# Deeper ring of transposed-key buffers for the sample scoring loop, with two of its slots borrowed from idle tensors

A Trainium2 kernel in raw Bass, reviewed for correctness before it was run.

## The reference

~~~python
import math, functools
import jax, jax.numpy as jnp
from jax import lax
import numpy as np
D_MODEL = 1024
BATCH = 1
SEQ = 256
DEPTH = 1
DEC_BATCH = 8
DEC_SEQ = 1
PAST_LEN = 1024
PAGE_SIZE = 128
N_HEADS_A = 8
HEAD_DIM_A = 64
MOBA_BLOCK = 256
MOBA_TOPK = 3
N_HEADS_B = 4
HEAD_DIM_B = 64
V_DIM_B = 2 * HEAD_DIM_B
WIDTH_A = N_HEADS_A * HEAD_DIM_A
WIDTH_B = N_HEADS_B * 2 * HEAD_DIM_B
D_IN = 3 * WIDTH_A + 3 * WIDTH_B + 2 * D_MODEL
D_FF = 2816
N_MOD = 9
Q_BLOCK = 128
RMS_EPS = 1e-6
kernel_name = "hybrid_moba_diffattn_macaron_step"
def rms_norm(x, g):
    xf = x.astype(jnp.float32)
    y = xf * lax.rsqrt(jnp.mean(xf * xf, axis=-1, keepdims=True) + RMS_EPS)
    return (y * g.astype(jnp.float32)).astype(x.dtype)
def swiglu(h, w_gate, w_up, w_down):
    return (jax.nn.silu(h @ w_gate) * (h @ w_up)) @ w_down
def alibi_slopes(n_heads):
    return jnp.asarray([2.0 ** (-8.0 * (i + 1) / n_heads) for i in range(n_heads)], dtype=jnp.float32)
def lambda_init(layer):
    return 0.8 - 0.6 * math.exp(-0.3 * layer)
def moba_select(q, q_pos, k_means):
    H, Q, _ = q.shape
    nb = k_means.shape[1]
    q_blk = q_pos // MOBA_BLOCK
    score = jnp.einsum("hqd,hnd->hqn", q, k_means, preferred_element_type=jnp.float32)
    fully_past = jnp.arange(nb, dtype=jnp.int32)[None, :] < q_blk[:, None]
    score = jnp.where(fully_past[None], score, -jnp.inf)
    n_top = min(MOBA_TOPK, nb)
    _, top = lax.top_k(score, n_top)
    top_valid = jnp.arange(n_top, dtype=jnp.int32)[None, :] < q_blk[:, None]
    idx = jnp.concatenate([top.astype(jnp.int32),
                           jnp.broadcast_to(q_blk[None, :, None], (H, Q, 1))], axis=-1)
    valid = jnp.concatenate([jnp.broadcast_to(top_valid[None], (H, Q, n_top)),
                             jnp.ones((H, Q, 1), dtype=bool)], axis=-1)
    return idx, valid
def moba_attend(q, q_pos, k_sel, v_sel, key_pos, valid, slopes):
    H, Q, J, BS = key_pos.shape
    s = jnp.einsum("hqd,hqjkd->hqjk", q, k_sel, preferred_element_type=jnp.float32) * (q.shape[-1] ** -0.5)
    dist = (q_pos[None, :, None, None] - key_pos).astype(jnp.float32)
    s = s - slopes[:, None, None, None] * dist
    mask = valid[..., None] & (key_pos <= q_pos[None, :, None, None])
    s = jnp.where(mask, s, -jnp.inf)
    p = jax.nn.softmax(s.reshape(H, Q, J * BS), axis=-1).reshape(H, Q, J, BS)
    out = jnp.einsum("hqjk,hqjkd->hqd", p, v_sel.astype(jnp.float32))
    return out.astype(q.dtype)
def moba_prompt(q, k, v):
    B, S, H, DH = q.shape
    nb = -(-S // MOBA_BLOCK)
    pad = nb * MOBA_BLOCK - S
    padw = ((0, 0), (0, pad), (0, 0), (0, 0))
    kb = jnp.pad(k, padw).reshape(B, nb, MOBA_BLOCK, H, DH).transpose(0, 3, 1, 2, 4)
    vb = jnp.pad(v, padw).reshape(B, nb, MOBA_BLOCK, H, DH).transpose(0, 3, 1, 2, 4)
    k_means = jnp.mean(kb.astype(jnp.float32), axis=3)
    qh = q.transpose(0, 2, 1, 3)
    n_chunks = S // Q_BLOCK
    heads = jnp.arange(H, dtype=jnp.int32)[:, None, None]
    slopes = alibi_slopes(H)
    def one_block(i):
        b = i // n_chunks
        start = (i % n_chunks) * Q_BLOCK
        qc = lax.dynamic_slice_in_dim(qh[b], start, Q_BLOCK, axis=1)
        pos = start + jnp.arange(Q_BLOCK, dtype=jnp.int32)
        idx, valid = moba_select(qc, pos, k_means[b])
        key_pos = idx[..., None] * MOBA_BLOCK + jnp.arange(MOBA_BLOCK, dtype=jnp.int32)
        return moba_attend(qc, pos, kb[b, heads, idx], vb[b, heads, idx], key_pos, valid, slopes)
    out = lax.map(one_block, jnp.arange(B * n_chunks, dtype=jnp.int32))
    return out.reshape(B, n_chunks, H, Q_BLOCK, DH).transpose(0, 1, 3, 2, 4).reshape(B, S, H, DH)
def moba_sample(q, k_new, v_new, k_pool, v_pool, layer, page_table):
    DB, T, H, DH = q.shape
    n_pages = page_table.shape[1]
    past = n_pages * PAGE_SIZE
    nb = -(-(past + T) // MOBA_BLOCK)
    pad = nb * MOBA_BLOCK - past - T
    heads = jnp.arange(H, dtype=jnp.int32)[:, None, None]
    slopes = alibi_slopes(H)
    pos = past + jnp.arange(T, dtype=jnp.int32)
    def one_seq(q_s, k_s, v_s, pt):
        k_past = k_pool[layer, pt].reshape(past, H, DH)
        k_full = jnp.concatenate([k_past, k_s.astype(k_past.dtype),
                                  jnp.zeros((pad, H, DH), k_past.dtype)], axis=0)
        kb = k_full.reshape(nb, MOBA_BLOCK, H, DH).transpose(2, 0, 1, 3)
        k_means = jnp.mean(kb.astype(jnp.float32), axis=2)
        qh = q_s.transpose(1, 0, 2)
        idx, valid = moba_select(qh, pos, k_means)
        key_pos = idx[..., None] * MOBA_BLOCK + jnp.arange(MOBA_BLOCK, dtype=jnp.int32)
        k_sel = kb[heads, idx]
        in_past = key_pos < past
        page = pt[jnp.clip(key_pos // PAGE_SIZE, 0, n_pages - 1)]
        head_b = jnp.broadcast_to(heads[..., None], key_pos.shape)
        v_past = v_pool[layer, page, key_pos % PAGE_SIZE, head_b]
        v_cur = v_s[jnp.clip(key_pos - past, 0, T - 1), head_b]
        v_sel = jnp.where(in_past[..., None], v_past, v_cur.astype(v_past.dtype))
        return moba_attend(qh, pos, k_sel, v_sel, key_pos, valid, slopes)
    out = jax.vmap(one_seq)(q, k_new, v_new, page_table)
    return out.transpose(0, 2, 1, 3).astype(q.dtype)
def diff_attend(q, q_pos, k, v, key_pos, lam, slopes):
    s = jnp.einsum("bhcqd,bhckd->bhcqk", q, k, preferred_element_type=jnp.float32) * (q.shape[-1] ** -0.5)
    dist = (q_pos[:, None] - key_pos[None, :]).astype(jnp.float32)
    s = s - slopes[None, :, None, None, None] * dist
    s = jnp.where(key_pos[None, :] <= q_pos[:, None], s, -jnp.inf)
    p = jax.nn.softmax(s, axis=-1)
    w = p[:, :, 0] - lam * p[:, :, 1]
    return jnp.einsum("bhqk,bhkd->bhqd", w, v.astype(jnp.float32)).astype(q.dtype)
def diff_prompt(q, k, v, lam):
    B, S, H = q.shape[:3]
    qh = q.transpose(0, 2, 3, 1, 4)
    kh = k.transpose(0, 2, 3, 1, 4)
    vh = v.transpose(0, 2, 1, 3)
    key_pos = jnp.arange(S, dtype=jnp.int32)
    slopes = alibi_slopes(H)
    n_chunks = S // Q_BLOCK
    def one_block(c):
        start = c * Q_BLOCK
        qc = lax.dynamic_slice_in_dim(qh, start, Q_BLOCK, axis=3)
        pos = start + jnp.arange(Q_BLOCK, dtype=jnp.int32)
        return diff_attend(qc, pos, kh, vh, key_pos, lam, slopes)
    out = lax.map(one_block, jnp.arange(n_chunks, dtype=jnp.int32))
    return out.transpose(1, 0, 3, 2, 4).reshape(B, S, H, V_DIM_B)
def diff_sample(q, k_new, v_new, k_pool, v_pool, layer, page_table, lam):
    DB, T, H = q.shape[:3]
    past = page_table.shape[1] * PAGE_SIZE
    k_past = k_pool[layer, page_table].reshape(DB, past, H, 2, HEAD_DIM_B)
    v_past = v_pool[layer, page_table].reshape(DB, past, H, V_DIM_B)
    k_all = jnp.concatenate([k_past, k_new.astype(k_past.dtype)], axis=1)
    v_all = jnp.concatenate([v_past, v_new.astype(v_past.dtype)], axis=1)
    pos = past + jnp.arange(T, dtype=jnp.int32)
    key_pos = jnp.arange(past + T, dtype=jnp.int32)
    out = diff_attend(q.transpose(0, 2, 3, 1, 4), pos, k_all.transpose(0, 2, 3, 1, 4),
                      v_all.transpose(0, 2, 1, 3), key_pos, lam, alibi_slopes(H))
    return out.transpose(0, 2, 1, 3).astype(q.dtype)
def prompt_attend(q_a, k_a, v_a, q_b, k_b, v_b, lam):
    return moba_prompt(q_a, k_a, v_a), diff_prompt(q_b, k_b, v_b, lam)
def sample_attend(q_a, k_a, v_a, q_b, k_b, v_b, lam, k_moba_pool, v_moba_pool,
                  k_diff_pool, v_diff_pool, page_table, layer):
    o_a = moba_sample(q_a, k_a, v_a, k_moba_pool, v_moba_pool, layer, page_table)
    o_b = diff_sample(q_b, k_b, v_b, k_diff_pool, v_diff_pool, layer, page_table, lam)
    return o_a, o_b
def decoder_layer(x, c, lp, lam_init, attend):
    B, T, _ = x.shape
    mod = (jax.nn.silu(c) @ lp["w_ada"] + lp["b_ada"]).reshape(B, 1, N_MOD, D_MODEL)
    sh1, sc1, g1, sh2, sc2, g2, sh3, sc3, g3 = [mod[:, :, i] for i in range(N_MOD)]
    h = rms_norm(x, lp["norm_ffn1"]) * (1.0 + sc1) + sh1
    x = x + 0.5 * g1 * swiglu(h, lp["ffn1_w_gate"], lp["ffn1_w_up"], lp["ffn1_w_down"])
    h = rms_norm(x, lp["norm_mix"]) * (1.0 + sc2) + sh2
    proj = h @ lp["w_in"]
    cuts = [WIDTH_A, 2 * WIDTH_A, 3 * WIDTH_A, 3 * WIDTH_A + WIDTH_B,
            3 * WIDTH_A + 2 * WIDTH_B, 3 * WIDTH_A + 3 * WIDTH_B, 3 * WIDTH_A + 3 * WIDTH_B + D_MODEL]
    q_a, k_a, v_a, q_b, k_b, v_b, g_a, g_b = jnp.split(proj, cuts, axis=-1)
    q_a = rms_norm(q_a.reshape(B, T, N_HEADS_A, HEAD_DIM_A), lp["qn_moba"])
    k_a = rms_norm(k_a.reshape(B, T, N_HEADS_A, HEAD_DIM_A), lp["kn_moba"])
    v_a = v_a.reshape(B, T, N_HEADS_A, HEAD_DIM_A)
    q_b = rms_norm(q_b.reshape(B, T, N_HEADS_B, 2, HEAD_DIM_B), lp["qn_diff"])
    k_b = rms_norm(k_b.reshape(B, T, N_HEADS_B, 2, HEAD_DIM_B), lp["kn_diff"])
    v_b = v_b.reshape(B, T, N_HEADS_B, V_DIM_B)
    lam = (jnp.exp(jnp.sum(lp["lambda_q1"].astype(jnp.float32) * lp["lambda_k1"].astype(jnp.float32)))
           - jnp.exp(jnp.sum(lp["lambda_q2"].astype(jnp.float32) * lp["lambda_k2"].astype(jnp.float32)))
           + lam_init)
    o_a, o_b = attend(q_a, k_a, v_a, q_b, k_b, v_b, lam)
    o_b = rms_norm(o_b, lp["subln_diff"]) * (1.0 - lam_init)
    y_a = o_a.reshape(B, T, WIDTH_A) @ lp["w_branch_moba"]
    y_b = o_b.reshape(B, T, WIDTH_B) @ lp["w_branch_diff"]
    mixed = (jax.nn.sigmoid(g_a) * y_a + jax.nn.sigmoid(g_b) * y_b) @ lp["w_out"]
    x = x + g2 * mixed
    h = rms_norm(x, lp["norm_ffn2"]) * (1.0 + sc3) + sh3
    x = x + 0.5 * g3 * swiglu(h, lp["ffn2_w_gate"], lp["ffn2_w_up"], lp["ffn2_w_down"])
    rows = (k_a, v_a, k_b.reshape(B, T, N_HEADS_B, 2 * HEAD_DIM_B), v_b)
    return x, rows
def setup_inputs(seed: int = 0) -> dict:
    key = jax.random.key(seed)
    ks = iter(jax.random.split(key, 48))
    f32 = jnp.float32
    n_pages = PAST_LEN // PAGE_SIZE
    n_used = DEC_BATCH * n_pages
    n_phys = n_used + max(1, n_used // 4)
    def nrm(shape, scale=1.0):
        return jax.random.normal(next(ks), shape, f32) * scale
    def gain(shape):
        return 1.0 + 0.02 * nrm(shape)
    page_table = jax.random.permutation(next(ks), n_phys)[:n_used].reshape(DEC_BATCH, n_pages).astype(jnp.int32)
    return {
        "x_prompt": nrm((BATCH, SEQ, D_MODEL)),
        "x_sample": nrm((DEC_BATCH, DEC_SEQ, D_MODEL)),
        "cache_k_moba": nrm((DEPTH, n_phys, PAGE_SIZE, N_HEADS_A, HEAD_DIM_A)),
        "cache_v_moba": nrm((DEPTH, n_phys, PAGE_SIZE, N_HEADS_A, HEAD_DIM_A)),
        "cache_k_diff": nrm((DEPTH, n_phys, PAGE_SIZE, N_HEADS_B, 2 * HEAD_DIM_B)),
        "cache_v_diff": nrm((DEPTH, n_phys, PAGE_SIZE, N_HEADS_B, V_DIM_B)),
        "page_table": page_table,
        "c_prompt": nrm((BATCH, D_MODEL)),
        "c_sample": nrm((DEC_BATCH, D_MODEL)),
        "w_ada": nrm((DEPTH, D_MODEL, N_MOD * D_MODEL), 0.5 * D_MODEL ** -0.5),
        "b_ada": nrm((DEPTH, N_MOD * D_MODEL), 0.02),
        "norm_ffn1": gain((DEPTH, D_MODEL)),
        "ffn1_w_gate": nrm((DEPTH, D_MODEL, D_FF), D_MODEL ** -0.5),
        "ffn1_w_up": nrm((DEPTH, D_MODEL, D_FF), D_MODEL ** -0.5),
        "ffn1_w_down": nrm((DEPTH, D_FF, D_MODEL), D_FF ** -0.5),
        "norm_mix": gain((DEPTH, D_MODEL)),
        "w_in": nrm((DEPTH, D_MODEL, D_IN), D_MODEL ** -0.5),
        "qn_moba": gain((DEPTH, HEAD_DIM_A)),
        "kn_moba": gain((DEPTH, HEAD_DIM_A)),
        "qn_diff": gain((DEPTH, HEAD_DIM_B)),
        "kn_diff": gain((DEPTH, HEAD_DIM_B)),
        "lambda_q1": nrm((DEPTH, HEAD_DIM_B), 0.1),
        "lambda_k1": nrm((DEPTH, HEAD_DIM_B), 0.1),
        "lambda_q2": nrm((DEPTH, HEAD_DIM_B), 0.1),
        "lambda_k2": nrm((DEPTH, HEAD_DIM_B), 0.1),
        "subln_diff": gain((DEPTH, V_DIM_B)),
        "w_branch_moba": nrm((DEPTH, WIDTH_A, D_MODEL), WIDTH_A ** -0.5),
        "w_branch_diff": nrm((DEPTH, WIDTH_B, D_MODEL), WIDTH_B ** -0.5),
        "w_out": nrm((DEPTH, D_MODEL, D_MODEL), D_MODEL ** -0.5),
        "norm_ffn2": gain((DEPTH, D_MODEL)),
        "ffn2_w_gate": nrm((DEPTH, D_MODEL, D_FF), D_MODEL ** -0.5),
        "ffn2_w_up": nrm((DEPTH, D_MODEL, D_FF), D_MODEL ** -0.5),
        "ffn2_w_down": nrm((DEPTH, D_FF, D_MODEL), D_FF ** -0.5),
    }
def reference(x_prompt, x_sample, cache_k_moba, cache_v_moba, cache_k_diff, cache_v_diff, page_table,
              c_prompt, c_sample, w_ada, b_ada, norm_ffn1, ffn1_w_gate, ffn1_w_up, ffn1_w_down,
              norm_mix, w_in, qn_moba, kn_moba, qn_diff, kn_diff, lambda_q1, lambda_k1, lambda_q2,
              lambda_k2, subln_diff, w_branch_moba, w_branch_diff, w_out, norm_ffn2, ffn2_w_gate,
              ffn2_w_up, ffn2_w_down):
    y_prompt, y_sample = x_prompt, x_sample
    rows_prompt, rows_sample = [], []
    for l in range(DEPTH):
        lp = {
            "w_ada": w_ada[l], "b_ada": b_ada[l],
            "norm_ffn1": norm_ffn1[l], "ffn1_w_gate": ffn1_w_gate[l], "ffn1_w_up": ffn1_w_up[l],
            "ffn1_w_down": ffn1_w_down[l], "norm_mix": norm_mix[l], "w_in": w_in[l],
            "qn_moba": qn_moba[l], "kn_moba": kn_moba[l], "qn_diff": qn_diff[l], "kn_diff": kn_diff[l],
            "lambda_q1": lambda_q1[l], "lambda_k1": lambda_k1[l], "lambda_q2": lambda_q2[l],
            "lambda_k2": lambda_k2[l], "subln_diff": subln_diff[l],
            "w_branch_moba": w_branch_moba[l], "w_branch_diff": w_branch_diff[l], "w_out": w_out[l],
            "norm_ffn2": norm_ffn2[l], "ffn2_w_gate": ffn2_w_gate[l], "ffn2_w_up": ffn2_w_up[l],
            "ffn2_w_down": ffn2_w_down[l],
        }
        lam_init = lambda_init(l)
        y_prompt, r_p = decoder_layer(y_prompt, c_prompt, lp, lam_init, prompt_attend)
        attend_s = functools.partial(sample_attend, k_moba_pool=cache_k_moba, v_moba_pool=cache_v_moba,
                                     k_diff_pool=cache_k_diff, v_diff_pool=cache_v_diff,
                                     page_table=page_table, layer=l)
        y_sample, r_s = decoder_layer(y_sample, c_sample, lp, lam_init, attend_s)
        rows_prompt.append(r_p)
        rows_sample.append(r_s)
    k_moba_prompt = jnp.stack([r[0] for r in rows_prompt])
    v_moba_prompt = jnp.stack([r[1] for r in rows_prompt])
    k_diff_prompt = jnp.stack([r[2] for r in rows_prompt])
    v_diff_prompt = jnp.stack([r[3] for r in rows_prompt])
    k_moba_sample = jnp.stack([r[0] for r in rows_sample])
    v_moba_sample = jnp.stack([r[1] for r in rows_sample])
    k_diff_sample = jnp.stack([r[2] for r in rows_sample])
    v_diff_sample = jnp.stack([r[3] for r in rows_sample])
    return (y_prompt, y_sample, k_moba_prompt, v_moba_prompt, k_diff_prompt, v_diff_prompt,
            k_moba_sample, v_moba_sample, k_diff_sample, v_diff_sample)
_drawn_inputs = setup_inputs
def setup_inputs(seed=0):
    import zlib
    import numpy as np
    out = dict(_drawn_inputs(seed))
    spreads = {}
    factors = {'norm_ffn1': 8.0,
     'norm_mix': 2.861,
     'qn_moba': 64.0,
     'kn_moba': 8.058,
     'qn_diff': 25.713,
     'kn_diff': 8.621,
     'lambda_q1': 8.0,
     'lambda_k1': 8.0,
     'lambda_q2': 4.705,
     'lambda_k2': 3.129,
     'subln_diff': 64.0,
     'norm_ffn2': 21.955,
     'cache_v_moba': 2.727}
    for name, (base, spread) in spreads.items():
        noise = np.random.default_rng([zlib.crc32(name.encode()), seed]).standard_normal(out[name].shape)
        drawn = base * np.exp(spread * noise) if base else spread * noise
        out[name] = __import__('jax').numpy.asarray(drawn.astype(out[name].dtype))
    for name, factor in factors.items():
        out[name] = (out[name] * factor).astype(out[name].dtype)
    return out
~~~

## The kernel before

This version passed the check below.

Parts that the change does not touch are left out, as marked.

~~~python
from contextlib import ExitStack
import numpy as np
import concourse.bass as bass
from concourse import mybir
F32 = mybir.dt.float32
F32R = mybir.dt.float32r
I32 = mybir.dt.int32
ALU = mybir.AluOpType
ACT = mybir.ActivationFunctionType
AX = mybir.AxisListType
P = 128
D = 1024
KC = D // P
TP = 256
TS = 8
T = TP + TS
FF = 2816
FC = FF // P
NPAIR = FC // 2
NMOD = 9
PAST = 1024
PAGE = 128
NPG = PAST // PAGE
NPHYS = 80
EPS = 1e-6
LAM_INIT = 0.2
UNIT = 2048
SLOTS = 4
ADAC = NMOD * D // 512
KVS = 3
BIG = 1e30
W_FF1, W_DN1 = 0, 22
W_QKV, W_GATE, W_BR, W_OUT = 34, 46, 54, 58
W_FF2, W_DN2 = 62, 84
ADA_PRO = 4
def stream_plan():
    plan = []
    ada = lambda c: [("ada", c, 0), ("ada", c, 1)]
    for c in range(ADA_PRO):
        plan += ada(c)
    for i in range(NPAIR):
        plan += [("w", W_FF1 + 2 * i)] + ada(ADA_PRO + i) + [("w", W_FF1 + 2 * i + 1)]
    for i in range(3):
        plan += [("w", W_DN1 + 4 * i + u) for u in range(4)] + ada(ADA_PRO + NPAIR + i)
    plan += [("w", n) for n in range(W_QKV, W_DN2 + 12)]
    return plan
PLAN = stream_plan()
def slots():
    where, fills, before = {}, {}, {}
    last = [None] * SLOTS
    age, count = list(range(-SLOTS, 0)), [0] * SLOTS
    for i, key in enumerate(PLAN):
        lent = key[0] == "w" and W_GATE <= key[1] < W_OUT
        s = min(range(SLOTS - 1 if lent else SLOTS), key=lambda j: age[j])
        age[s] = i
        count[s] += 1
        where[key], fills[key], before[key] = s, count[s], last[s]
        last[s] = key
    return where, fills, before
WHERE, FILLS, BEFORE = slots()
LENT = SLOTS - 1
LENT_LAST = max(n for kind, n, *_ in PLAN if kind == "w" and n < W_GATE and WHERE[(kind, n)] == LENT)
def slot_of(key):
    return WHERE[key]
def landed(key):
    return 16 * FILLS[key]
CW = {}
def _columns():
    at = 0
    for name, w in (("ident", 128), ("blockdiag", 128), ("ones", 128), ("half", 2), ("sel9", 9), ("sel8", 8), ("perm", 128), ("sel4", 4),
                    ("negslope", 1), ("pageslope", 8), ("coef1", 1), ("coeflam", 1), ("rowA", 1), ("tri", 16),
                    ("dist", 384), ("distrow", 128), ("maskA", 512), ("maskB", 512)):
        CW[name] = (at, w)
        at += w
    return at
NCONST = _columns()
def slope_of_row(j):
    return 2.0 ** -(j + 1) if j < 8 else 2.0 ** (-2.0 * ((j - 8) // 2 + 1))
def constants():
    c = np.zeros((P, NCONST), np.float32)
    def put(name, a):
        c[:, CW[name][0]:CW[name][0] + CW[name][1]] = a
    p = np.arange(P)
    put("ident", np.eye(P))
    put("blockdiag", p[:, None] // 64 == p[None] // 64)
    put("ones", 1.0)
    put("half", np.stack([p < 64, p >= 64], 1))
    put("sel9", (p[:, None] % 32) == np.arange(9)[None])
    row_s, row_j = p % 32 // 4, 8 * (p % 4 // 2) + 2 * (p // 32) + p % 2
    put("sel8", row_s[:, None] == np.arange(8)[None])
    put("perm", (64 * (row_j // 8) + 8 * row_s + row_j % 8)[:, None] == p[None])
    put("sel4", (p[:, None] % 32 // 8) == np.arange(4)[None])
    slope = np.array([slope_of_row(j) for j in row_j])
    put("negslope", -slope[:, None])
    put("pageslope", slope[:, None] * 128.0 * np.arange(8)[None])
    isb1 = (row_j >= 8) & (p % 2 == 1)
    put("coef1", (~isb1)[:, None])
    put("coeflam", isb1[:, None])
    put("rowA", (row_j < 8)[:, None])
    n = np.arange(4)
    put("tri", np.broadcast_to((n[None, :] < n[:, None]).reshape(1, 16), (P, 16)))
    k = np.arange(256)
    d0 = np.where(k[None, :128] <= p[:, None], p[:, None] - k[None, :128], BIG)
    d1 = np.where(k[None] <= p[:, None] + 128, p[:, None] + 128 - k[None], BIG)
    put("dist", np.concatenate([d0, d1], 1))
    put("distrow", np.broadcast_to(PAST - np.arange(128)[None], (P, 128)))
    col = np.arange(512)
    put("maskA", col[None] // 64 == p[:, None] % 8)
    put("maskB", col[None] // 128 == p[:, None] % 8 // 2)
    return c
R_BADA, R_N1, R_N2, R_N3, R_QNA, R_KNA, R_QNB, R_KNB, R_SUB, R_LQ, R_LK, NROWS = 0, 72, 80, 88, 96, 97, 98, 99, 100, 101, 102, 103
class Chain:
    def __init__(self, eng, sem):
        self.eng, self.sem, self.base, self.n = eng, sem, 0, 0
    def link(self, ins):
        ins.then_inc(self.sem, 1)
        self.n += 1
        self.eng.wait_ge(self.sem, self.base + self.n)
    def enter(self, i, first, per):
        self.base, self.n, self.per = self.n + (i - first) * per, 0, per
        self.at = self.base
    def leave(self, before, count):
        assert self.n == self.per
        self.base, self.n = 0, before + count * self.per
def build(nc, A, O):
    ctx = ExitStack()
    with ctx:
        at = [((nc.sbuf_base + 31) // 32) * 32]
        end = nc.sbuf_usable_end
        def place(name, shape, dt=F32, where=None):
            size = int(np.prod(shape[1:])) * 4
            where = where if where is not None else at
            h = nc.alloc_sbuf_tensor_at(name, shape, dt, offset=where[0])
            where[0] = (where[0] + size + 31) // 32 * 32
            assert where[0] <= end, (name, where[0], end)
            return h
        def sem(name):
            return ctx.enter_context(nc.semaphore(name))
        const = place("const", [P, NCONST])
        raw_at = [at[0] + 4 * UNIT * s for s in range(SLOTS)]
        raw = [place(f"raw{s}", [P, UNIT]) for s in range(SLOTS)]
        whi = [place(f"whi{s}", [P, UNIT], F32R) for s in range(2)]
        wlo = [place(f"wlo{s}", [P, UNIT], F32R) for s in range(2)]
        x = place("x", [P, KC, T])
        hhi_at = at[0]
        hhi = place("hhi", [P, KC, T], F32R)
        hlo_at = at[0]
        hlo = place("hlo", [P, KC, T], F32R)
        mod = place("mod", [P, NMOD * KC, 9])
        par = place("par", [P, NROWS])
        adarow = place("adarow", [P, 512])
        csilu = place("csilu", [P, KC, 32])
        work_at = at[0]
        work = place("work", [P, KC, T])
        rstd = place("rstd", [P, 2, T])
        misc = place("misc", [P, 64])
        tmps = place("tmps", [P, 2, TS])
        ptab = place("ptab", [1, TS * NPG], I32)
        region = at[0]
        r = [region]
        ahi = place("ahi", [P, FC, T], F32R, r)
        alo = place("alo", [P, FC, T], F32R, r)
        sil = place("sil", [P, 2, T], where=r)
        act = place("act", [P, 2, T], where=r)
        yst = place("yst", [P, 2, D], where=r)
        ysts = place("ysts", [TS, D], where=r)
        r = [region]
        xtok = place("xtok", [P, 2, D], where=r)
        xtoks = place("xtoks", [TS, D], where=r)
        rows = place("rows", [NROWS, P], where=r)
        crow = place("crow", [72, P], where=r)
        r = [region]
        kv = [[place(f"kv{a}{s}", [P, 4, 512], where=r) for s in range(KVS - 1)] for a in "AB"]
        kv_lent = [place("kvA_lent", [P, 4, 512], where=[raw_at[LENT]]), place("kvB_lent", [P, 4, 512], where=[work_at])]
        qT = place("qT", [P, KC, T], where=r)
        kT = place("kT", [P, KC, T], where=r)
        vtok = place("vtok", [P, 2, D], where=r)
        vtoks = place("vtoks", [TS, D], where=r)
        gT = place("gT", [P, 2 * KC, T], where=r)
        stat = place("stat", [P, 64], where=r)
        sall_at = r[0]
        probT = place("probT", [P, NPG, P], where=r)
        area = r[0]
        qpad = [place(f"qpad{s}", [P, KC, 64], where=[sall_at + s * KC * 64 * 4]) for s in range(2)]
        r = [area]
        vT = [place(f"vT{p}", [P, 2, T], where=r) for p in range(2)]
        kst = place("kst", [P, 2, 256], where=r)
        ksts = place("ksts", [TS, 256], where=r)
        sqb = place("sqb", [P, 2, T], where=r)
        r = [area]
        kTs = [[place(f"kTs{a}{s}", [P, 512], where=r) for s in range(2)] for a in "AB"]
        r = [area]
        prob = place("prob", [P, PAST], where=r)
        b0 = place("b0", [P, P], where=r)
        ecur = place("ecur", [P, P], where=r)
        dcur = place("dcur", [TS, P], where=r)
        plog = [place(f"plog{h}", [P, 384], where=r) for h in range(2)]
        pts_at = r[0]
        r = [area]
        om = place("om", [P, 2, 512], where=r)
        r = [pts_at]
        pts = [place(f"pts{h}", [P, 384], where=r) for h in range(2)]
        ncur = place("ncur", [P, 1], where=r)
        ev0 = place("ev0", [P, P], where=r)
        osq = place("osq", [P, 4, T], where=[hhi_at + 4 * T * 4])
        r = [hlo_at]
        wpad = [place(f"wpad{s}", [P, NPG, 2, 56], where=r) for s in range(2)]
        bank = ctx.enter_context(nc.psum_tensor("bank", [P, 8, 512], F32))
        def C(name, lo=0, hi=None):
            a, w = CW[name]
            return const[:, a + lo:a + (w if hi is None else hi)]
        ident = C("ident")
        s_raw = [sem(f"raw_landed{s}") for s in range(SLOTS)]
        s_rows, s_crow, s_x, s_const = sem("rows_landed"), sem("crow_landed"), sem("x_landed"), sem("const_landed")
        s_const_late, s_ptab = sem("late_const_landed"), sem("page_table_landed")
        s_hi, s_lo, s_gemm = sem("hi_ready"), sem("lo_ready"), sem("gemm_done")
        s_ada, s_adarow, s_sel, s_mod = sem("ada_multiplied"), sem("adarow_ready"), sem("ada_turned"), sem("mod_ready")
        s_zero = sem("csilu_zeroed")
        s_parT, s_par, s_csilu = sem("params_turned"), sem("params_ready"), sem("csilu_ready")
        s_xT, s_xfirst = sem("x_turned"), sem("x_first")
        s_sq, s_ssum, s_var, s_rstd = sem("squares_ready"), sem("squares_summed"), sem("variance_ready"), sem("rstd_ready")
        s_ohi, s_olo, s_turned_g = sem("ohi_ready"), sem("olo_ready"), sem("gated_moba")
        s_h, s_hhi, s_hlo = sem("h_ready"), sem("hhi_ready"), sem("hlo_ready")
        s_sil, s_act, s_ahi, s_alo = sem("silu_ready"), sem("act_ready"), sem("ahi_ready"), sem("alo_ready")
        s_xup = sem("x_updated")
        s_coef = sem("coefficients_ready")
        s_lamsum, s_lamexp = sem("lambda_sums"), sem("lambda_exp")
        s_proj, s_nsum, s_nvar, s_nrstd, s_qk = sem("proj_out"), sem("head_squares_summed"), sem("head_variance"), sem("head_rstd"), sem("qk_ready")
        s_turn, s_tok, s_rowout = sem("kv_turned"), sem("kv_tokens_ready"), sem("kv_rows_stored")
        s_qpad, s_kTp = sem("q_padded"), [sem(f"k_turned{a}") for a in "AB"]
        s_kv = [[sem(f"kv_landed{a}{s}") for s in range(KVS)] for a in "AB"]
        s_kTs, s_kS = [sem(f"k_turned_ready{a}") for a in "AB"], [sem(f"k_scored{a}") for a in "AB"]
        s_ncur = sem("own_scores_ready")
        s_sig, s_sigend = sem("gate_out"), sem("last_gates_ready")
        s_ecur, s_cur = sem("current_products"), sem("current_scores")
        s_logit, s_prob, s_pscaled, s_diag = sem("logits_ready"), sem("probs_ready"), sem("probs_scaled"), sem("diag_ready")
        s_dps, s_dcur = sem("current_weights_psum"), sem("current_weights_ready")
        s_pT, s_pTs = sem("probs_turned"), sem("probs_turned_ready")
        s_pv, s_pvd, s_om, s_ext = sem("v_used"), sem("sample_out"), sem("sample_masked"), sem("sample_extracted")
        s_psc, s_plog, s_pexp, s_pscale = sem("prompt_scores"), sem("prompt_logits"), sem("prompt_exp"), sem("prompt_probs")
        s_ppT, s_pps, s_po, s_pout = sem("prompt_probs_turned"), sem("prompt_probs_ready"), sem("prompt_out"), sem("prompt_out_ready")
        s_samp, s_wzero, s_wpad = sem("sample_out_ready"), sem("weights_zeroed"), sem("weights_padded")
        s_osq, s_osum, s_ovar, s_orstd, s_o = sem("o_squares"), sem("o_summed"), sem("o_variance"), sem("o_rstd"), sem("o_ready")
        s_mix = sem("mix_ready")
        s_yT, s_ys, s_yout = sem("y_turned"), sem("y_staged"), sem("y_stored")
        s_vch, s_ach = sem("vector_steps"), sem("scalar_steps")
        block = ctx.enter_context(nc.Block())
        gate_w = (A["ffn1_w_gate"], A["ffn2_w_gate"])
        up_w = (A["ffn1_w_up"], A["ffn2_w_up"])
        down_w = (A["ffn1_w_down"], A["ffn2_w_down"])
        def km(w):
            return w[0].rearrange("(k p) n -> p k n", p=P)
        def ff_block(w, i):
            return km(w)[:, :, bass.ds(i * 256, 256)]
        def fixed_block(n):
            for first, w in ((W_DN1, down_w[0]), (W_DN2, down_w[1])):
                if first <= n < first + 12:
                    cb, third = divmod(n - first, 3)
                    k1 = min(FC, 8 * third + 8)
                    return km(w)[:, 8 * third:k1, cb * 256:cb * 256 + 256], k1 - 8 * third, 256
            if W_QKV <= n < W_BR:
                c = (n - W_QKV) * 256
                return km(A["w_in"])[:, :, c:c + 256], KC, 256
            if W_BR <= n < W_OUT:
                w = A["w_branch_diff"] if n >= W_BR + 2 else A["w_branch_moba"]
                c = (n - W_BR) % 2 * 512
                return km(w)[:, :, c:c + 512], 4, 512
            c = (n - W_OUT) * 256
            return km(A["w_out"])[:, :, c:c + 256], KC, 256
        def half_view(tensor, key, t):
            n = key[1]
            nk, w = (KC, 256) if W_FF1 <= n < W_DN1 or W_FF2 <= n < W_DN2 else fixed_block(n)[1:]
            return tensor[:, 0:nk * w].rearrange("p (k n) -> p k n", k=nk)[:, :, t * w // 2:(t + 1) * w // 2]
        def half_done(n, t):
            return 2 * n + t + 1
        CACHE_K = (A["cache_k_moba"][0].rearrange("n t h d -> n t (h d)"), A["cache_k_diff"][0].rearrange("n t h d -> n t (h d)"))
        CACHE_V = (A["cache_v_moba"][0].rearrange("n t h d -> n t (h d)"), A["cache_v_diff"][0].rearrange("n t h d -> n t (h d)"))
        def kv_slot(ab, use):
            if use % KVS < KVS - 1:
                return kv[ab][use % KVS]
            return kv_lent[ab]
        def page_ids(eng, s):
            _, ids = nc.values_load_multi_w_load_instructions(ptab[0:1, NPG * s:NPG * s + NPG], engines=[eng.engine], min_val=0, max_val=NPHYS - 1)
            return ids
        def load_half(eng, ab, cache, ids, half, use):
            for q in range(4):
                page = ids[4 * half + q]
                eng.dma_start(kv_slot(ab, use)[:, q, :], cache[bass.ds(page, 1)].rearrange("a t d -> (a t) d")).then_inc(s_kv[ab][use % KVS], 16)
        def kv_landed(use):
            return 64 * (use // KVS + 1)
        held = [None, None]
        def kv_load(eng, ab, use):
            s, half = divmod(use % 16, 2)
            if half == 0:
                held[ab] = page_ids(eng, s)
            prev = use - KVS
            if use == KVS - 1:
                if ab == 0:
                    eng.wait_ge(s_lo, half_done(LENT_LAST, 1))
                else:
                    eng.wait_ge(s_ecur, 1)
            if 0 <= prev < 16:
                eng.wait_ge(s_kTs[ab], 4 * prev + 4)
            elif prev >= 16:
                eng.wait_ge(s_pv, 2 * (prev - 16) + ab + 1)
            load_half(eng, ab, (CACHE_K if use < 16 else CACHE_V)[ab], held[ab], half, use)
        def chunk_of(ab, g):
            return (g + 2 * ab) % 4
        def turned_chunk(eng, ab, s, g, copy):
            eng.wait_ge(s_kTp[ab], NPG * s + g + 1)
            if NPG * s + g >= 2:
                eng.wait_ge(s_kS[ab], NPG * s + g - 1)
            copy(kTs[ab][g % 2][:, :], bank[:, 2 + 2 * (g % 2) + ab, :]).then_inc(s_kTs[ab], 1)
        def gate(eng, s, func):
            eng.wait_ge(s_gemm, half_done(W_GATE + s, 1))
            b = 2 if s == 7 else 0
            nc.scalar.activation(gT[:, 2 * s:2 * s + 2, :], bank[:, b:b + 2, 0:T], func).then_inc(s_sig, 1)
        @block.sync
        def _(sp):
            def slot_free(key, shift=0):
                prev = BEFORE[key]
                if prev is None:
                    return
                if slot_of(key) == LENT and key[0] == "w" and prev[0] == "w" and prev[1] < W_GATE <= key[1]:
                    sp.wait_ge(s_pv, 2 * (4 * TS - 1 - (4 * TS - 1 - (KVS - 1)) % KVS - 16) + 1)
                if prev[0] == "ada":
                    sp.wait_ge(s_ada, prev[1] + 1 + shift)
                else:
                    sp.wait_ge(s_lo, half_done(prev[1], 1) + 2 * shift)
            def load_ada(c, half, key, shift=0):
                slot_free(key, shift)
                src = A["w_ada"][0].rearrange("(k p) n -> p k n", p=P)[:, 4 * half:4 * half + 4, bass.ds(c * 512, 512)]
                s = slot_of(key)
                sp.dma_start(raw[s][:, :].rearrange("p (k n) -> p k n", k=4), src).then_inc(s_raw[s], 16)
            def load_w(n):
                src, nk, w = fixed_block(n)
                slot_free(("w", n))
                s = slot_of(("w", n))
                sp.dma_start(raw[s][:, 0:nk * w].rearrange("p (k n) -> p k n", k=nk), src).then_inc(s_raw[s], 16)
            def load_ff(w, i, key, shift=0):
                slot_free(key, shift)
                s = slot_of(key)
                sp.dma_start(raw[s][:, :].rearrange("p (k n) -> p k n", k=KC), ff_block(w, i)).then_inc(s_raw[s], 16)
            for c in range(ADA_PRO):
                for half in range(2):
                    load_ada(c, half, ("ada", c, half))
            def ff1_step(i, first, rate):
                d = i - first if rate else 0
                load_ff(gate_w[0], i, ("w", W_FF1 + 2 * first), 2 * d)
                load_ada(ADA_PRO + i, 0, ("ada", ADA_PRO + first, 0), d)
                load_ada(ADA_PRO + i, 1, ("ada", ADA_PRO + first, 1), d)
                load_ff(up_w[0], i, ("w", W_FF1 + 2 * first + 1), 2 * d)
            ff1_step(0, 0, 0)
            with sp.Fori(1, NPAIR) as i:
                ff1_step(i, 1, 1)
            for i in range(3):
                for u in range(4):
                    load_w(W_DN1 + 4 * i + u)
                c = ADA_PRO + NPAIR + i
                for half in range(2):
                    load_ada(c, half, ("ada", c, half))
            for u in range(6):
                load_w(W_QKV + u)
            sp.wait_ge(s_ptab, 16)
            sp.wait_ge(s_gemm, half_done(W_QKV - 1, 1))
            for use in range(KVS - 1):
                kv_load(sp, 0, use)
            for u in range(6, 12):
                load_w(W_QKV + u)
            for n in range(W_GATE, W_GATE + 3):
                load_w(n)
            kv_load(sp, 0, KVS - 1)
            for s in range(TS):
                load_w(W_GATE + 3 + s)
                kv_load(sp, 0, 2 * s + KVS)
                kv_load(sp, 0, 2 * s + KVS + 1)
            for use in range(2 * TS + KVS, 4 * TS):
# ... lines 378 to 429 left out
        def _(a):
# ... lines 431 to 555 left out
            for s in range(TS):
                if s == 0:
                    a.wait_ge(s_rowout, 16 * 16)
                    a.wait_ge(s_turn, 8)
                for g in range(NPG):
                    if g == 2 and 1 <= s <= 6:
                        gate(a, s - 1, ACT.Sigmoid)
# ... lines 563 to 646 left out
        def _(v):
# ... lines 648 to 796 left out
            for buf in range(2):
                ins = dve.memset(qpad[buf][:, :, :], 0.0)
            ch.link(ins)
            def pad_q(s):
                if s >= 2:
                    for ab in range(2):
                        v.wait_ge(s_kS[ab], NPG * (s - 1))
                for h in range(2):
                    ins = dve.tensor_scalar(qpad[s % 2][:, :, 30 + h], qT[:, :, TP + s], C("half", h, h + 1), None, ALU.mult)
                ins.then_inc(s_qpad, 1)
            pad_q(0)
# ... lines 808 to 822 left out
            for s in range(TS):
                for g in range(NPG):
                    if g == 4 and s <= 6:
                        lo(W_GATE + s + 1, 1)
# ... lines 827 to 831 left out
            for ab in range(2):
                v.wait_ge(s_kS[ab], NPG * TS)
            v.wait_ge(s_const_late, 16)
            ch.link(dve.tensor_scalar(b0[:, :], C("distrow"), C("negslope"), None, ALU.mult))
# ... lines 836 to 849 left out
            ch.link(dve.tensor_tensor(stat[:, 48:56].rearrange("p (b g) -> p b g", b=4), C("pageslope").rearrange("p (b g) -> p b g", b=4), pen, ALU.add))
            for g in range(NPG):
                ins = dve.scalar_tensor_tensor(out=prob[:, 128 * g:128 * g + 128], in0=bank[:, 6 + g // 4, 128 * (g % 4):128 * (g % 4) + 128],
                                               scalar=stat[:, 48 + g:49 + g], in1=b0[:, :], op0=ALU.add, op1=ALU.add)
# ... lines 854 to 965 left out
        def _(pe):
            mm = nc.tensor.matmul
            def product(b, slot, k, w, col, xh, xl, start, stop):
                wh = whi[slot][:, k * w + col:k * w + col + P]
                wl = wlo[slot][:, k * w + col:k * w + col + P]
                out = bank[:, b, 0:T]
                mm(out, wh, xh, start=start, stop=False)
                mm(out, wh, xl, start=False, stop=False)
                return mm(out, wl, xh, start=False, stop=stop)
            def block_half(b, n, parity, half, xh, xl, nk=KC, w=256, k0=0, first=True, last=True, chunks=None):
                pe.wait_ge(s_lo, half_done(n, half))
# ... lines 977 to 983 left out
            def ada(c, key_c=None, d=0):
# ... lines 985 to 987 left out
                for half in range(2):
# ... lines 989 to 991 left out
                    for j in range(4):
                        ins = mm(bank[32 * j:32 * j + 32, 4, :], csilu[:, 4 * half + j, :], raw[s][:, 512 * j:512 * j + 512], start=(half == 0), stop=(half == 1))
                ins.then_inc(s_ada, 1)
            def ada_turn(c):
# ... lines 996 to 998 left out
                for t in range(4):
                    ins = mm(bank[:, 5, 9 * t:9 * t + 9], adarow[:, P * t:P * t + P], C("sel9"), start=True, stop=True)
                ins.then_inc(s_sel, 1)
            def norm_sum(t, cb):
                pe.wait_ge(s_sq, 4 * t + cb + 1)
                for c in (2 * cb, 2 * cb + 1):
                    ins = mm(bank[:, 6, 0:T], C("ones"), work[:, c, :], start=(c == 0), stop=(c == KC - 1))
                if cb == 3:
                    ins.then_inc(s_ssum, 1)
# ... lines 1008 to 1025 left out
            pe.wait_ge(s_par, 2)
            mm(bank[:, 6, 0:2], C("ones"), misc[:, 2:4], start=True, stop=True).then_inc(s_lamsum, 1)
            for c in range(1, ADA_PRO):
                ada(c)
# ... lines 1030 to 1096 left out
                        nc.tensor.transpose(bank[:, 4, 256 * tt + P * t:256 * tt + P * t + P], x[:, 2 * cb + t, P * tt:P * tt + P], ident)
                    ins = nc.tensor.transpose(bank[0:TS, 5, P * t:P * t + P], x[:, 2 * cb + t, TP:T], ident)
                ins.then_inc(s_yT, 1)
            down(W_DN1, NPAIR, NPAIR, 0, True)
            nk = tk = 0
            for u in range(14):
                n = W_QKV + u
                if u < 12:
                    if u >= 2:
                        pe.wait_ge(s_proj, u - 1)
                    else:
                        pe.wait_ge(s_xup, 4)
                    block_half(2 * (u % 2), n, n % 2, 0, hhi, hlo, chunks=(s_hlo, lambda k: KC + k + 1) if u == 0 else None)
                w = u - 1
                kind = w % 6 // 2
                if 0 < u < 13 and kind < 2:
                    pe.wait_ge(s_proj, w + 1)
                    if nk:
                        pe.wait_ge(s_nvar, nk)
                    for t in range(2):
                        ins = mm(bank[:, 6 + t, 0:T], C("blockdiag"), sqb[:, t, :], start=True, stop=True)
                    ins.then_inc(s_nsum, 1)
                    nk += 1
                w = u - 2
                kind = w % 6 // 2
                if w >= 0 and kind > 0:
                    ab, p = w // 6, w % 2
                    if kind == 1:
                        pe.wait_ge(s_qk, 4 * ab + p + 3)
                    else:
                        pe.wait_ge(s_proj, w + 1)
                    if tk:
                        pe.wait_ge(s_tok, 2 * tk)
                    else:
                        pe.wait_ge(s_mod, ADAC)
                    for t in range(2):
                        src = kT[:, 4 * ab + 2 * p + t, :] if kind == 1 else vT[p][:, t, :]
                        for tt in range(2):
                            nc.tensor.transpose(bank[:, 4, 256 * tt + P * t:256 * tt + P * t + P], src[:, P * tt:P * tt + P], ident)
                        ins = nc.tensor.transpose(bank[0:TS, 5, P * t:P * t + P], src[:, TP:T], ident)
                    ins.then_inc(s_turn, 1)
                    tk += 1
                if u < 12:
                    block_half(2 * (u % 2), n, n % 2, 1, hhi, hlo)
            pe.wait_ge(s_ecur, 1)
            mm(bank[:, 7, 0:1], ev0[:, :], C("ones", 0, 1), start=True, stop=True).then_inc(s_cur, 1)
            def chunk_turn(s, g):
                for ab in range(2):
                    use = 2 * s + g // 4
                    m = chunk_of(ab, g)
                    if g % 4 == 0:
                        pe.wait_ge(s_kv[ab][use % KVS], kv_landed(use))
                    if NPG * s + g >= 2:
                        pe.wait_ge(s_kTs[ab], NPG * s + g - 1)
                    b = 2 + 2 * (g % 2) + ab
                    for q in range(4):
                        ins = nc.tensor.transpose(bank[:, b, P * q:P * q + P], kv_slot(ab, use)[:, q, P * m:P * m + P], ident)
                    ins.then_inc(s_kTp[ab], 1)
            def chunk_scores(s, g):
                pe.wait_ge(s_qpad, s + 1)
                for ab in range(2):
                    m = chunk_of(ab, g)
                    at_ = 30 - (4 * s + 2 * ab)
                    pe.wait_ge(s_kTs[ab], NPG * s + g + 1)
                    mm(bank[32 * m:32 * m + 32, 6 + g // 4, :], qpad[s % 2][:, 4 * ab + m, at_:at_ + 32], kTs[ab][g % 2][:, :],
                       start=(s == 0 and g % 4 < 2), stop=(s == TS - 1 and g % 4 >= 2)).then_inc(s_kS[ab], 1)
            def gate_block(s, halves=(0, 1)):
                if s == 0:
                    pe.wait_ge(s_proj, 12)
                else:
                    pe.wait_ge(s_sig, s if s < 7 else 6)
                for t in halves:
                    block_half(2 if s == 7 else 0, W_GATE + s, (W_GATE + s) % 2, t, hhi, hlo)
            pe.wait_ge(s_proj, 12)
            pe.wait_ge(s_tok, 16)
            pe.wait_ge(s_nvar, nk)
            chunk_turn(0, 0)
            chunk_turn(0, 1)
            pe.wait_ge(s_ncur, 1)
            for s in range(TS):
                for g in range(0, NPG, 2):
                    for ahead in (g + 2, g + 3):
                        if ahead < NPG:
                            chunk_turn(s, ahead)
                        elif s + 1 < TS:
                            chunk_turn(s + 1, ahead - NPG)
                    chunk_scores(s, g)
                    chunk_scores(s, g + 1)
                    if s < 6 and g % 4 == 2:
                        gate_block(s, (g // 4,))
            gate_block(6)
            gate_block(7)
            def prompt_scores(c):
                for h in range(2):
                    r0, r1 = 64 * h, 64 * h + 64
                    mm(bank[:, h, 0:128], qT[r0:r1, c, 0:128], kT[r0:r1, c, 0:128], start=True, stop=True)
                    mm(bank[:, h, 128:384], qT[r0:r1, c, 128:256], kT[r0:r1, c, 0:256], start=True, stop=True).then_inc(s_psc, 1)
            pe.wait_ge(s_sig, 7)
            prompt_scores(0)
            pe.wait_ge(s_pscaled, 1)
            for g in range(NPG):
                ins = mm(bank[:, 6 + g // 4, P * (g % 4):P * (g % 4) + P], prob[:, P * g:P * g + P], C("perm"), start=True, stop=True)
            ins.then_inc(s_pT, 1)
            pe.wait_ge(s_diag, 1)
            pe.wait_ge(s_sig, TS)
            mm(bank[0:TS, 3, 0:P], C("sel8"), ecur[:, :], start=True, stop=True).then_inc(s_dps, 1)
            def o_sum(c):
                pe.wait_ge(s_pout, c + 1)
                if c > 4:
                    pe.wait_ge(s_ovar, c - 4)
                mm(bank[:, 7, 0:TP], C("ones"), osq[:, c - 4, 0:TP], start=True, stop=True).then_inc(s_osum, 1)
            npp = 0
            pe.wait_ge(s_pTs, 1)
            pe.wait_ge(s_dcur, 1)
            for c in range(KC):
                if c == 4:
                    pe.wait_ge(s_om, 1)
                pe.wait_ge(s_wpad, c + 1)
                w0 = 24 - 8 * (c % 4)
                for half in range(2):
                    for ab in range(2):
                        use = 16 + 2 * c + half
                        pe.wait_ge(s_kv[ab][use % KVS], kv_landed(use))
                        for q in range(4):
                            ins = mm(bank[32 * q:32 * q + 32, 4 + ab, :], wpad[c % 2][:, 4 * half + q, ab, w0:w0 + 32], kv_slot(ab, use)[:, q, :],
                                     start=(half == 0 and c % 4 == 0), stop=(half == 1 and q > 0 and c % 4 == 3))
                        ins.then_inc(s_pv, 1)
                if c % 4 == 3:
                    for ab in range(2):
                        r0 = 64 * ab + 32 * (c // 4)
                        ins = mm(bank[0:32, 4 + ab, :], dcur[:, r0:r0 + 32], vtoks[:, 512 * ab:512 * ab + 512], start=False, stop=True)
                    ins.then_inc(s_pvd, 1)
                for h in range(2 if c < 4 else 1):
# ... lines 1230 to 1245 left out
                for h in range(2 if c < 4 else 1):
                    wd = 64 if c < 4 else 128
                    v0 = P * c + 64 * h
                    out = bank[64 * h:64 * h + wd, 2, :]
                    mm(out[:, 0:TP], vtok[:, 0, v0:v0 + wd], pts[h][:, 0:256], start=True, stop=False)
                    ins = mm(out[:, 128:TP], vtok[:, 1, v0:v0 + wd], pts[h][:, 256:384], start=False, stop=True)
                ins.then_inc(s_po, 1)
                if c % 4 == 3:
                    pe.wait_ge(s_om, c // 4 + 1)
                    for f in range(KC):
                        ins = mm(bank[:, 3, TS * f + c - 3:TS * f + c + 1], om[:, f // 4, P * (f % 4):P * (f % 4) + P], C("sel4"), start=True, stop=True)
                    ins.then_inc(s_ext, 1)
            o_sum(KC - 1)
            for q in range(4):
# ... lines 1260 to 1266 left out
                for t in range(2):
                    block_half(4 * half, n, n % 2, t, hhi, hlo, nk=4, w=512, k0=4 * ab)
                    if q == 0 and t == 0:
                        pe.wait_ge(s_osq, 1)
                        pe.wait_ge(s_ovar, 4)
                        mm(bank[:, 7, TP:TP + 32].rearrange("p (c s) -> p c s", s=TS), C("ones"), osq[:, :, TP:T],
                           start=True, stop=True).then_inc(s_osum, 1)
            for cb in range(4):
# ... lines 1275 to 1293 left out
OUTS = [("y_prompt", (1, TP, D)), ("y_sample", (TS, 1, D)),
# ... lines 1295 to 1298 left out
DIRECT = ["x_prompt", "x_sample", "cache_k_moba", "cache_v_moba", "cache_k_diff", "cache_v_diff", "page_table", "w_ada",
          "ffn1_w_gate", "ffn1_w_up", "ffn1_w_down", "w_in", "w_branch_moba", "w_branch_diff", "w_out",
          "ffn2_w_gate", "ffn2_w_up", "ffn2_w_down"]
def kernel(**inputs):
# ... lines 1303 to 1314 left out
    A = {k: nc.dram_tensor(f"in_{k}", a.shape, mybir.dt.from_np(a.dtype), kind="ExternalInput").ap() for k, a in arrays.items()}
    O = {k: nc.dram_tensor(f"out_{k}", s, F32, kind="ExternalOutput").ap() for k, s in OUTS}
# ... lines 1317 to 1320 left out
~~~

## The change

The sample path transposes cached K pages on TensorE, copies them out of PSUM into `kTs`, and multiplies them by the padded queries. The change deepens the `kTs` ring from two to four buffers per cache (`KTS = 4`), so a copy waits only for the score matmul four chunks back and the copying engines can run further ahead of TensorE. Three buffers per cache stay in the phase's overlay region. The fourth reuses `rstd` for the MoBA cache and `adarow` for the differential cache, both idle while the scores are made.

~~~diff
--- before.py
+++ after.py
@@ -27,8 +27,9 @@
 UNIT = 2048
 SLOTS = 4
 ADAC = NMOD * D // 512
 KVS = 3
+KTS = 4
 BIG = 1e30
 W_FF1, W_DN1 = 0, 22
 W_QKV, W_GATE, W_BR, W_OUT = 34, 46, 54, 58
 W_FF2, W_DN2 = 62, 84
@@ -147,12 +148,14 @@
         hlo_at = at[0]
         hlo = place("hlo", [P, KC, T], F32R)
         mod = place("mod", [P, NMOD * KC, 9])
         par = place("par", [P, NROWS])
+        adarow_at = at[0]
         adarow = place("adarow", [P, 512])
         csilu = place("csilu", [P, KC, 32])
         work_at = at[0]
         work = place("work", [P, KC, T])
+        rstd_at = at[0]
         rstd = place("rstd", [P, 2, T])
         misc = place("misc", [P, 64])
         tmps = place("tmps", [P, 2, TS])
         ptab = place("ptab", [1, TS * NPG], I32)
@@ -187,9 +190,11 @@
         kst = place("kst", [P, 2, 256], where=r)
         ksts = place("ksts", [TS, 256], where=r)
         sqb = place("sqb", [P, 2, T], where=r)
         r = [area]
-        kTs = [[place(f"kTs{a}{s}", [P, 512], where=r) for s in range(2)] for a in "AB"]
+        kTs = [[place(f"kTs{a}{s}", [P, 512], where=r) for s in range(KTS - 1)] for a in "AB"]
+        kTs[0].append(place("kTsA_last", [P, 512], where=[rstd_at]))
+        kTs[1].append(place("kTsB_last", [P, 512], where=[adarow_at]))
         r = [area]
         prob = place("prob", [P, PAST], where=r)
         b0 = place("b0", [P, P], where=r)
         ecur = place("ecur", [P, P], where=r)
@@ -307,11 +312,11 @@
         def chunk_of(ab, g):
             return (g + 2 * ab) % 4
         def turned_chunk(eng, ab, s, g, copy):
             eng.wait_ge(s_kTp[ab], NPG * s + g + 1)
-            if NPG * s + g >= 2:
-                eng.wait_ge(s_kS[ab], NPG * s + g - 1)
-            copy(kTs[ab][g % 2][:, :], bank[:, 2 + 2 * (g % 2) + ab, :]).then_inc(s_kTs[ab], 1)
+            if NPG * s + g >= KTS:
+                eng.wait_ge(s_kS[ab], NPG * s + g - KTS + 1)
+            copy(kTs[ab][g % KTS][:, :], bank[:, 2 + 2 * (g % 2) + ab, :]).then_inc(s_kTs[ab], 1)
         def gate(eng, s, func):
             eng.wait_ge(s_gemm, half_done(W_GATE + s, 1))
             b = 2 if s == 7 else 0
             nc.scalar.activation(gT[:, 2 * s:2 * s + 2, :], bank[:, b:b + 2, 0:T], func).then_inc(s_sig, 1)
@@ -1157,9 +1162,9 @@
                 for ab in range(2):
                     m = chunk_of(ab, g)
                     at_ = 30 - (4 * s + 2 * ab)
                     pe.wait_ge(s_kTs[ab], NPG * s + g + 1)
-                    mm(bank[32 * m:32 * m + 32, 6 + g // 4, :], qpad[s % 2][:, 4 * ab + m, at_:at_ + 32], kTs[ab][g % 2][:, :],
+                    mm(bank[32 * m:32 * m + 32, 6 + g // 4, :], qpad[s % 2][:, 4 * ab + m, at_:at_ + 32], kTs[ab][g % KTS][:, :],
                        start=(s == 0 and g % 4 < 2), stop=(s == TS - 1 and g % 4 >= 2)).then_inc(s_kS[ab], 1)
             def gate_block(s, halves=(0, 1)):
                 if s == 0:
                     pe.wait_ge(s_proj, 12)
~~~

## The check

The check is the build for the chip, then a run in the instruction-level simulator with its race detector on. The run must end, and the outputs must be finite and agree with the reference within bounds. The ways it can end:

A. it passes
B. a data race: two accesses to the same memory (SBUF, PSUM or DRAM) that nothing orders, a PSUM bank conflict among them
C. a semaphore race: a wait that different increments can meet, or an increment or clear that is not ordered with a wait and can change what the wait sees
D. deadlock or hang: instructions wait on each other for ever, whether the build finds the cycle, the simulator stops, or the run times out
E. NaN or inf turns up in an output or on the way
F. wrong values: finite, but they differ from the reference by more than the check allows
G. a read of memory that was never written or still holds another tile's data, or an access out of bounds
H. the build refuses the kernel: no space, an operand or instruction that the hardware rules do not allow, or a check of the builder such as low-precision accumulation
I. the chip stops the program with an error

## The review, before the run

**Ring arithmetic.** With index i = NPG*s + g, the copy into slot `g % KTS` waits for `s_kS[ab] >= i - KTS + 1`, which is i-3. That count means scores 0..i-4 are done, and i-4 is the last user of the slot. NPG = 8 is a multiple of 4, so `g % KTS` continues correctly across s. The reader uses the same index and waits for `s_kTs[ab] >= i + 1`. Safe.

**PSUM.** The bank is still `2 + 2 * (g % 2) + ab`. TensorE waits for `s_kTs >= i - 1` before refilling it, so the copy of i-2 has finished. The ring depth does not enter. Safe.

**Deadlock.** Every changed wait is weaker than before and no increment was removed. Safe.

**Slot over `rstd`.** It needs 2048 bytes and `rstd` holds 2·264·4 = 2112. The head norms appear to finish with it at `s_qk`. TensorE waits for s_qk = 8 at the last K transpose, before any `s_kTp`. The o-norm comes after the scores in TensorE order. Looks safe, although the lines that use `rstd` are not shown.

**Slot over `adarow`.** Both are 2048 bytes. `pe.wait_ge(s_mod, ADAC)` precedes the chunk turns, and the ada work is then over. Safe.

**The region at `area`.** The comprehension places A0, A1, A2, B0, B1, B2 in turn, so B2 is at area+10240..12288. With two slots per cache the ring ended at area+8192.

The other overlays there include:
- `vT`, `kst`, `ksts`, `sqb`: 0..9408.
- `prob` 0..4096, `b0` to 4608, `ecur` to 5120, `dcur` to 5632, two `plog` to 8704, so `pts_at` is area+8704.
- `pts` 8704..11776, `ncur` at 11776, `ev0` at 11808..12320.

The old ring stopped short of `pts_at`. The new B2 covers `pts[1]`, `ncur` and most of `ev0`.

`ev0` is dead by then: its only visible TensorE read is `mm(bank[:, 7, 0:1], ev0[:, :], ...)`, which precedes the loop. `pts` is written later, after the prompt scores.

`ncur` is different. It saves the new token's own score out of bank 7 before the chunk scores overwrite that bank, which is why TensorE has `pe.wait_ge(s_ncur, 1)` before scoring. The softmax after the loop has to read it, so it must live through the loop.

The copy for ab=1, g=2 writes `kTs[1][2]`. Column (11776-10240)/4 = 384 of that buffer is `ncur`, on all 128 partitions. This happens at g=2 and g=6 of every s, 16 times in all, and the last write leaves a cached key element there.

**Would the race detector see it?** The `ncur` write reaches TensorE through `s_ncur`. `chunk_turn(0, 2)` is issued after that wait, and the copy waits for `s_kTp >= 3`. The vector work after the loop waits for `s_kS[ab] >= NPG * TS`, which follows every copy. All three accesses are ordered, so the overwrite is silent.

**Size of the error.** MoBA own scores have a spread near 64·8·8/8 = 512, against about 64 for cached keys. Where the true own score is large and positive it should take nearly all the weight. A replacement of order 1 gives it almost none. The differential branch suffers likewise, and `subln_diff` then scales it by 64. If the shift uses the same corrupted `ncur`, the exponentials stay finite. `y_sample` would be wrong, while the prompt output and K/V rows are untouched.

**Second doubt.** A2 now covers area+4096..6144, which is mostly `kst`. The scalar engine waits for `s_rowout` = 256 and `s_turn` = 8. If the vector engine copies cache A and has no such wait in the hidden lines, A2 could race with the last K row store.

**Build.** The region's old high-water mark from `ev0` was area+12320, so the new end at 12288 adds no space. Dtypes and shapes are unchanged.

The place that deserves least trust is the overlap of `kTsB2` with `ncur`.

A 0.07, B 0.12, C 0.01, D 0.01, E 0.04, F 0.72, G 0.01, H 0.01, I 0.01

Forecast: F

## The result

The version read memory that it had not written, or went out of bounds.

~~~text
RuntimeError: Attempt to read data for sbuf tensor ncur_117 (id: 74) accessed memory that's potentially conflicting with
  - kTsB2_105 (line 134, 
~~~

## The repair

A later version passed the same check. Against the failing version:

~~~diff
--- before.py
+++ after.py
@@ -151,18 +151,19 @@
         par = place("par", [P, NROWS])
         adarow_at = at[0]
         adarow = place("adarow", [P, 512])
         csilu = place("csilu", [P, KC, 32])
         work_at = at[0]
         work = place("work", [P, KC, T])
         rstd_at = at[0]
         rstd = place("rstd", [P, 2, T])
         misc = place("misc", [P, 64])
+        ncur = place("ncur", [P, 1])
         tmps = place("tmps", [P, 2, TS])
         ptab = place("ptab", [1, TS * NPG], I32)
         region = at[0]
         r = [region]
         ahi = place("ahi", [P, FC, T], F32R, r)
         alo = place("alo", [P, FC, T], F32R, r)
         sil = place("sil", [P, 2, T], where=r)
         act = place("act", [P, 2, T], where=r)
         yst = place("yst", [P, 2, D], where=r)
@@ -199,19 +200,18 @@
         b0 = place("b0", [P, P], where=r)
         ecur = place("ecur", [P, P], where=r)
         dcur = place("dcur", [TS, P], where=r)
         plog = [place(f"plog{h}", [P, 384], where=r) for h in range(2)]
         pts_at = r[0]
         r = [area]
         om = place("om", [P, 2, 512], where=r)
         r = [pts_at]
         pts = [place(f"pts{h}", [P, 384], where=r) for h in range(2)]
-        ncur = place("ncur", [P, 1], where=r)
         ev0 = place("ev0", [P, P], where=r)
         osq = place("osq", [P, 4, T], where=[hhi_at + 4 * T * 4])
         r = [hlo_at]
         wpad = [place(f"wpad{s}", [P, NPG, 2, 56], where=r) for s in range(2)]
         bank = ctx.enter_context(nc.psum_tensor("bank", [P, 8, 512], F32))
         def C(name, lo=0, hi=None):
             a, w = CW[name]
             return const[:, a + lo:a + (w if hi is None else hi)]
         ident = C("ident")
~~~

## Which parts matter

Each of these was run through the same check:

- only the part of the repair at lines 160 to 160 (from `tmps = place("tmps", [P, 2, TS])`) of the failing version: read memory that it had not written, or went out of bounds, as before

## Why

The ring for the differential cache grew from two slots in the overlay at `area` to three. Its third slot landed on `ncur`, a saved value that is still read after that slot has been written.

The addresses follow from the `place` calls, in bytes from `area`. The line `kTs = [[place(f"kTs{a}{s}", [P, 512], where=r) for s in range(KTS - 1)] for a in "AB"]` places six tensors of 2048 bytes. The sixth, `kTsB2`, occupies 10240 to 12288. The four-tensor ring before the change ended at 8192.

The next overlay starts again at `area`. `prob` ends at 4096, `b0` at 4608, `ecur` at 5120, `dcur` at 5632, and the two `plog` at 8704, which is `pts_at`. From there the two `pts` end at 11776, and `ncur = place("ncur", [P, 1], where=r)` puts `ncur` at 11776. That is column (11776 - 10240) / 4 = 384 of `kTsB2`, on every partition.

The order of events is as follows.

1. TensorE makes the own-token product in `bank[:, 7, 0:1]`. Before the loop it stands at `pe.wait_ge(s_ncur, 1)`, a semaphore named `own_scores_ready`. The lines that write `ncur` are left out.
2. TensorE then issues `chunk_turn(0, 2)`. The copy for ab = 1, s = 0, g = 2 writes `kTs[1][g % KTS]`, which is `kTsB2`, and so overwrites `ncur`.
3. The slot is filled at g = 2 and g = 6 for each of the eight s, 16 times in all.
4. A later instruction reads through the handle `ncur`. The simulator finds the bytes claimed by `kTsB2_105` and stops with "Attempt to read data for sbuf tensor ncur_117 (id: 74) accessed memory that's potentially conflicting with".

The run therefore ends at that read, before any output is compared.

The repair has two halves. One adds `ncur = place("ncur", [P, 1])` after `misc`, outside `region`, on bytes that no printed overlay covers. The other deletes the `where=r` placement.

The addition alone was run and failed as before. The later `place` binds the Python name `ncur` again, so the instructions still use the address inside `kTsB2`. The deletion is therefore necessary. The deletion alone is not run; it would leave `ncur` with no placement, so the addition is needed too.

Together they cure the fault and do not merely quiet the checker. `ncur` gets bytes of its own for the whole kernel, and the full ring depth and the slots borrowed from `rstd` and `adarow` stay.

The deletion also moves `ev0` down 32 bytes, counted from `area`, to 11776. It now lies wholly under `kTsB2`. That does no harm to its one printed TensorE read, `mm(bank[:, 7, 0:1], ev0[:, :], C("ones", 0, 1), start=True, stop=True)`, which comes before the loop.

The evidence does not settle which instruction made the refused read, since those lines are left out and the message is cut short. Nor does it show how far the outputs would have been off.

## On a chip

Yes: by the addresses in the code, the K copies would replace `ncur` with elements of transposed cached keys, and later reads would take those as the new token's own score. `y_sample` would be computed from wrong scores without an error being raised. This rests on the code alone; the size of the error was not run.

## The review in hindsight

The review named the overlap exactly: `kTsB2` at area+10240..12288, `ncur` at 11776, column 384. It inferred a read after the loop, which the printed lines do not show. It then chose F and gave G 0.01.

The step that went wrong is "All three accesses are ordered, so the overwrite is silent." The ordering argument answers only the race detector. It was assumed that nothing else watches the bytes, but here the simulator also refuses the read through `ncur` of bytes that `kTsB2` has since taken.

The code pointed that way. `place` makes a separate named tensor for each overlay through `nc.alloc_sbuf_tensor_at`. The last write to those bytes goes through `kTsB2` and the next read through `ncur`, with no write through `ncur` between them. That is letter G as listed: a read of memory that "still holds another tile's data". It stops the run before any value is compared, so the estimate of the numerical error could not decide the letter.

The judgements on the ring waits, the borrowed `rstd` and `adarow` slots and the dead `ev0` fit the repair, which kept all of them and passed.

## What to carry to other kernels

When a buffer ring inside a hand-placed overlay grows, recompute its new end and list every tensor of the other overlays that the added bytes cover. For each one, ask whether it is written before the ring fills those bytes and read afterwards, during the phase or after it; such a value needs bytes that the ring does not cover. Correct semaphore order does not make the reuse legal: a read through the old tensor after a write through the new one, with no write through the old one between them, can still stop the simulator as a read of another tensor's bytes. When moving a tensor, remove the old placement too, because a later assignment to the same Python name wins.
